# A change to a kernel

A Trainium2 kernel in raw Bass. Each change is traced through the code before it is run; then its result is given, and at the end why.

## The inputs

From the reference program:

~~~python
D_MODEL = 1024
BATCH = 1
SEQ = 1024
DEPTH = 2
DEC_BATCH = 1
DEC_SEQ = 64
PAST_LEN = 1024
CHUNK = 64
Q_BLOCK = 128
FOX_HEADS = 8
FOX_HD = 64
FOX_W = FOX_HEADS * FOX_HD
FOX_SCALE = FOX_HD ** -0.5
SWA_HEADS = 8
SWA_KV_HEADS = 2
SWA_GROUP = SWA_HEADS // SWA_KV_HEADS
SWA_HD = 64
SWA_W = SWA_HEADS * SWA_HD
SWA_KV_W = SWA_KV_HEADS * SWA_HD
SWA_SCALE = SWA_HD ** -0.5
SWA_WINDOW = 128
SWA_BACK_CHUNKS = SWA_WINDOW // CHUNK
SWA_KEEP = SWA_WINDOW
MIX_W = FOX_W + SWA_W
IN_SPLITS = (FOX_W, 2 * FOX_W, 3 * FOX_W, 3 * FOX_W + FOX_HEADS, 3 * FOX_W + FOX_HEADS + SWA_W, 3 * FOX_W + FOX_HEADS + SWA_W + SWA_KV_W)
IN_COLS = 3 * FOX_W + FOX_HEADS + SWA_W + 2 * SWA_KV_W
N_MEM = 256
MEM_HEADS = 4
MEM_HD = 128
MEM_W = MEM_HEADS * MEM_HD
MEM_SCALE = MEM_HD ** -0.5
D_FF = 2816
CONV_W = 3
ROPE_THETA = 10000.0
EPS = 1e-6
NEG = -1e30
kernel_name = 'hymba_fox_swa_sink_convglu_stream_step'
~~~

The reference program's inputs, by name, type and shape:

~~~text
x_prompt: float32 [1, 1024, 1024]
x_sample: float32 [1, 64, 1024]
mem_prompt: float32 [1, 256, 1024]
cache_fox_k: float32 [2, 1, 1024, 8, 64]
cache_fox_v: float32 [2, 1, 1024, 8, 64]
cache_fox_logf: float32 [2, 1, 1024, 8]
cache_swa_k: float32 [2, 1, 128, 2, 64]
cache_swa_v: float32 [2, 1, 128, 2, 64]
cache_mem_k: float32 [2, 1, 256, 4, 128]
cache_mem_v: float32 [2, 1, 256, 4, 128]
state_conv: float32 [2, 1, 2, 2816]
ln_mix: float32 [2, 1024]
w_in: float32 [2, 1024, 2312]
b_f: float32 [2, 8]
swa_sinks: float32 [2, 8]
w_out: float32 [2, 1024, 1024]
ln_mem: float32 [2, 1024]
ln_memtok: float32 [2, 1024]
w_mq: float32 [2, 1024, 512]
w_mk: float32 [2, 1024, 512]
w_mv: float32 [2, 1024, 512]
w_mo: float32 [2, 512, 1024]
ln_ffn: float32 [2, 1024]
w_up: float32 [2, 1024, 5632]
w_conv: float32 [2, 3, 2816]
b_conv: float32 [2, 2816]
w_down: float32 [2, 2816, 1024]
ln_final: float32 [1024]
~~~

## The kernel

This version passes the check below. Parts that the changes do not touch are left out, as marked.

~~~python
from contextlib import ExitStack, contextmanager
import numpy as np
import concourse.bass as bass
from concourse import mybir
F32 = mybir.dt.float32
F32R = mybir.dt.float32r
ACT = mybir.ActivationFunctionType
ALU = mybir.AluOpType
ds = bass.ds
DEPTH, D, SEQ, DEC, PAST = 2, 1024, 1024, 64, 1024
T = SEQ + DEC
KT = D // 128
FOX_H, HD = 8, 64
SWA_H, SWA_KV = 8, 2
PAIRS = FOX_H // 2
MEM, MEM_H = 256, 4
FF = 2816
FT = FF // 128
NB = SEQ // 128
KEEP = 128
EPS = 1e-6
NEG = -1e30
CH = [(0, 384), (384, 768), (768, T)]
# ... lines 24 to 45 left out
    def at(self, kind, more=0, scale=1):
        value = self.n[kind] * scale + more
        for turn, per in self.loops:
            if per[kind]:
                value = turn * (per[kind] * scale) + value
        return value
# ... lines 52 to 65 left out
    def add(self, kind, k=1):
        self.n[kind] += k
# ... lines 68 to 74 left out
    before = dict(place.n)
# ... lines 76 to 78 left out
    place.n = dict(before)
# ... lines 80 to 83 left out
    place.n = {k: before[k] + turns * per[k] for k in before}
# ... lines 85 to 92 left out
def slab_places():
    where, at = {}, [0]
    def put(key, n):
        where[key] = [at[0] + j for j in range(n)]
        at[0] += n
    put("f", 2)
    for p in range(PAIRS):
        if p % 2 == 0:
            put(("k", p), 2)
            put(("q", p), 2)
        put(("ck", p), 2)
        put(("v", p), 2)
        put(("cv", p), 2)
        if p % 2 == 0:
# ... lines 107 to 113 stand in the diff
    for p in range(PAIRS):
        put(("win", p), 1)
# ... lines 116 to 122 stand in the diff
        put(("mv", m), 2)
    put(("mq", 0), 2)
    for m in range(MEM_H):
        put(("mem", m), 1)
        if m < MEM_H - 1:
# ... lines 128 to 136 left out
    put(("down", FT // 2 - 1), 4)
    assert at[0] + 2 == N_SLABS
    return where
def slab_order():
    order = ["f", ("k", 0), ("q", 0), ("v", 0)]
# ... lines 142 to 155 stand in the diff
        order += [(part, f) for f in (2 * g, 2 * g + 1) for part in ("gate", "val")]
        if g:
            order.append(("down", g - 1))
    order.append(("down", FT // 2 - 1))
    return order
# ... lines 161 to 166 left out
def encoder_step(nc, xT, memT, slabs, layer_c, final_c, clogf, swa_tail_k, swa_tail_v,
                 o_y, o_fk, o_fv, o_lf, o_sk, o_sv, o_mk, o_mv, o_cv, o_tk, o_tv):
    ctx = ExitStack()
    with ctx:
        def sem(name):
            return ctx.enter_context(nc.semaphore(name))
        at = [(nc.sbuf_base + 31) // 32 * 32]
        def here(name, shape, dt, offset):
            return nc.alloc_sbuf_tensor_at(name, shape, dt, offset=offset)
# ... lines 176 to 182 left out
        HH, HL = (sb(n, [128, KT, T], F32R) for n in ("HH", "HL"))
# ... lines 184 to 206 left out
        RC = sb("RC", [128, 3, 2])
        QSH, QSL = (sb(n, [128, 128], F32R) for n in ("QSH", "QSL"))
        U0 = at[0]
        QH, QL = (sb(n, [128, T], F32R) for n in ("QH", "QL"))
        KH0, VH0 = at[0], at[0] + 2 * 4 * T
        KH, KL = (sb(n, [128, T], F32R) for n in ("KH", "KL"))
        VH, VL = (sb(n, [128, 9 * 128], F32R) for n in ("VH", "VL"))
        T32 = sb("T32", [128, T])
        XR0 = at[0]
        XR = sb("XR", [128, 3, T])
        PR0 = at[0]
        PR = sb("PR", [128, 3, T])
        PT0 = at[0]
# ... lines 220 to 223 left out
        SQ = [here(f"SQ{i}", [128, T], F32, o) for i, o in enumerate((PR0, PR0 + 4 * T, PR0 + 8 * T, PT0 + 4 * T, XR0 + 8 * T))]
        SQS = len(SQ)
        SQ_MO = [here(f"SQM{i}", [128, T], F32, o)[:] for i, o in enumerate((KH0, KH0 + 4 * T, VH0, VH0 + 4 * 1152))] + [SQ[4][:]]
        SQ = [t[:] for t in SQ]
# ... lines 228 to 230 left out
        assert 4 * N_C8 <= 8 * T and XR0 + 4 * KT * MEM <= PR0
        causal = here("causal", [128, 128], F32, VH0)
        tail_mask = here("tail_mask", [128, DEC], F32, VH0 + 4 * 128)
        FZ = here("FZ", [8, T], F32, KH0)
        FA = here("FA", [8, T], F32, KH0 + 4 * T)
# ... lines 236 to 241 stand in the diff
        MH = here("MH", [128, KT, MEM], F32R, HH0 + MEM_AT)
        ML = here("ML", [128, KT, MEM], F32R, HH0 + 4 * T * KT + MEM_AT)
        PW = here("PW", [128, 3, 512], F32, PR0)
        RX = here("RX", [128, T], F32, PR0 + 4 * 1536)
        QLS, MQLS = (here(n, [128, T], F32, o)[:] for n, o in (("QLS", U0 + 4 * T), ("MQLS", XR0 + 4 * T)))
        GXH, GXL = here("GXH", [128, T], F32R, XR0 - 4 * T), here("GXL", [128, T], F32R, PR0 + 4 * 1536)
        MQH, MQL = (here(n, [128, T], F32R, XR0 + 4 * T * i) for i, n in enumerate(("MQH", "MQL")))
        QUERIES = [(QH, QL), (MQH, MQL)]
        G1H, G1L = (here(n, [128, 2, T], F32R, U0 + i * 8 * T) for i, n in enumerate(("G1H", "G1L")))
        GP = here("GP", [128, 2, T + 4], F32, U0 + 16 * T)
# ... lines 252 to 257 left out
        PS = ctx.enter_context(nc.psum_tensor("PS", [128, 8 * 512], F32))
# ... lines 259 to 270 left out
        x_in = [sem(f"x_in{i}") for i in range(KT)]
        ident_in, const_in, mem_in, const_ok, memset_ok = (sem(n) for n in ("ident_in", "const_in", "mem_in", "const_ok", "memset_ok"))
        raw_in = [sem(f"raw_in{i}") for i in range(4)]
        w_hi, w_ready, w_used = sem("w_hi"), sem("w_ready"), sem("w_used")
        full = [sem("full0"), sem("full1")]
        free = [sem("free0"), sem("free1")]
        third_free = sem("third_free")
        part_full = sem("part_full")
        g_full, g_free = sem("g_full"), sem("g_free")
        hi_done = sem("hi_done")
        act_self, dve_self = sem("act_self"), sem("dve_self")
        e_ready = sem("e_ready")
        p_ready = sem("p_ready")
        p_used = sem("p_used")
        pt_used = sem("pt_used")
        o_full, o_free = sem("o_full"), sem("o_free")
        t32_out = sem("t32_out")
        sq_ready, sq_used = sem("sq_ready"), sem("sq_used")
        msq_ready, msq_used, mstat_ready, rm_ready = (sem(n) for n in ("msq_ready", "msq_used", "mstat_ready", "rm_ready"))
# ... lines 290 to 297 stand in the diff
        k32_out = sem("k32_out")
        y_ready = sem("y_ready")
        block = ctx.enter_context(nc.Block())
        def bank(i):
# ... lines 302 to 305 left out
        def over_tile(place, op, last_reader=False):
            s = place.bank_set()
            for src, a, b in parts(s):
                ins = op(src, a, b)
                if last_reader:
                    ins.then_inc(third_free if a == 768 else free[s], 1)
# ... lines 312 to 314 left out
        def tile_parts(key, out):
            return [("tile", key, c, out) for c in range(len(CH))]
        def down_parts(key, rows):
            return [("down", key, m, c, rows) for m in range(KT) for c in range(len(CH))]
        def memory_parts():
            return [("memory", part, m) for part in ("mk", "mv") for m in range(MEM_H)]
        def quanta(part):
            return 2 if part[0] == "down" else KT
        def spread(parts, slots):
            out = [[], [], []]
            whole, part = parts[:-1], parts[-1]
            for gap, p in zip(slots, whole):
                out[gap].append((p, quanta(p), True))
            rest = slots[len(whole):]
            for j, gap in enumerate(rest):
                n = quanta(part) * (j + 1) // len(rest) - quanta(part) * j // len(rest)
                out[gap].append((part, n, j == len(rest) - 1))
            return out
        def fox_fill(pair):
            n = 13
            key, query = (("k", pair + 1), ("q", pair + 1)) if pair < PAIRS - 1 else ("wk", ("wq", 0))
            k, q = tile_parts(key, "T32"), tile_parts(query, "QL")
            fill = {n - 1: spread(k[:2], (0, 1, 2)), n: spread(k[2:] + q[:2], (0, 1, 2)), n + 1: spread(q[2:], (0, 1, 2))}
            if pair:
# ... lines 339 to 349 stand in the diff
            fill = {c - 1: spread(third[c:c + 1], (0, 1, 2)) for c in range(len(CH))}
            fill |= {c + 7: spread(fourth[c:c + 1], (0, 1, 2)) for c in range(len(CH))}
            return fill | {m + 13: spread(d[3 * m:3 * m + 3], (0, 1, 2)) for m in range(KT)}
        def ended(fill, s, gap):
# ... lines 354 to 363 left out
        def with_rows(steps, rows):
            for k, st in enumerate(steps):
                st["rows"], st["first"] = rows, k == 0
            return steps
        def fox_steps(pair):
            steps = []
            order = []
# ... lines 371 to 389 left out
            tiles = [(j * 128, 128) for j in range(PAST // 128)]
            steps.insert(0, dict(kind="fox_s", pair=pair, width=PAST + DEC, heads=1,
                              pieces=[("set", 0, 0, PAST, XR[:, 2, 0:PAST], big, None),
                                      ("group", 0, PAST, DEC, XR[:, 2, PAST:T], NM1, None)],
# ... lines 394 to 400 stand in the diff
                n = 128 if i == 0 else 256
                steps.append(dict(kind="swa", i=i, pair=pair, width=512, heads=2,
                                  pieces=[("set", 512 * h, 256 * h, n, band[:, 256 - n:256],
                                           NSK[:, 2 * pair + h:2 * pair + h + 1], 2 * pair + h) for h in range(2)],
                                  groups=[[(256 * h + 128 * j, 128) for j in range(n // 128) for h in range(2)]],
                                  plan=both(n // 128, max(0, i - 1)),
                                  outs=[(kv, 64, 128 * h, 64 * h, i * 128, 128) for h in range(2)], scale=FOX_SCALE))
            steps.insert(0, dict(kind="swa_s", pair=pair, width=KEEP + DEC, heads=1,
                              pieces=[("set", 0, 0, KEEP + DEC, zero[:].to_broadcast([128, KEEP + DEC]),
# ... lines 410 to 416 stand in the diff
            steps = [dict(kind="mem", i=i, head=head, width=2 * MEM, heads=2,
                          pieces=[("set", 512 * h, MEM * h, MEM, zero[:].to_broadcast([128, MEM]), big, None) for h in range(2)],
                          groups=[[(MEM * h + 128 * j, 128) for j in range(MEM // 128) for h in range(2)]],
                          plan=both(MEM // 128, head * 2),
# ... lines 421 to 426 left out
        V_GROUPS = [[0, 1, 2], [3, 4], [5, 6], [7, 8]]
# ... lines 428 to 433 left out
        def _(sp):
# ... lines 435 to 447 left out
            sp.dma_start(MR[:, :, :], memT).then_inc(mem_in, 16)
# ... lines 449 to 477 left out
        def _(pe0):
# ... lines 479 to 485 left out
            def mm(pe, *a, **k):
                ins = pe.matmul(*a, **k)
# ... lines 488 to 501 left out
            def at(s, c):
                return THIRD if c == 2 else s * 1024 + c * 512
# ... lines 504 to 516 left out
            def done(s):
                signal(full[s], now=True)
                filled = free[s], place.set_count(2)
# ... lines 520 to 532 left out
            def project(pe, key, xh, xl, chunks, fresh=None):
                s = claim(pe)
                for half in range(2):
                    slot = slab(pe, key)
                    for ks in ((0, 1), (2,), (3,)):
                        steps = []
                        for k in ks:
                            kt = half * 4 + k
                            if fresh is not None and k == ks[-1]:
                                pe.wait_ge(h_ready, place.at("ntile", fresh + kt + 1))
                            steps.append([(w[:, slot, k * 128:(k + 1) * 128], x[:, kt, :])
                                          for w, x in ((WH, xh), (WH, xl), (WL, xh))])
                        products(pe, s, steps, chunks, kt == 1, kt == KT - 1)
                    if half == 0:
                        signal(w_used, now=True)
                filled = done(s)
                signal(w_used)
                return filled
# ... lines 551 to 574 left out
            def down(pe, rows, keys):
                slots = None
                for m in range(KT):
                    s = claim(pe)
                    if m % 4 == 0:
                        slots = slab_pair(pe, keys[m // 4])
                    steps = [[(w[:, slots[r], (m % 4) * 128:(m % 4 + 1) * 128], x)
                              for w, x in ((WH, rows[r][0]), (WH, rows[r][1]), (WL, rows[r][0]))] for r in range(2)]
                    if m % 4 < 3:
                        products(pe, s, steps, CH, True, True)
                    else:
                        products(pe, s, steps[:1], CH, True, False)
                        signal(w_used, now=True)
                        products(pe, s, steps[1:], CH, False, True)
                    done(s)
                    if m % 4 == 3:
                        signal(w_used)
# ... lines 592 to 674 left out
            def value_tiles(pe, src, tiles_of, rows_of, filled):
                pe.wait_ge(*filled)
                for tiles in tiles_of:
                    wait_apart(pe, const_ok, 5, [(g_free, place.at("group", 1))])
                    b = 6 + place.n["group"] % 2
                    for j, tile in enumerate(tiles):
                        rows = rows_of(tile)
# ... lines 682 to 685 left out
            def value_hook(pe, filled):
                value_tiles(pe, T32, V_GROUPS, own_values, filled)
                held_groups[:] = [place.at("group", 2)] * len(held_groups)
            def scores(pe, st):
                s = claim(pe)
                o = s * 1024
                def product(out, width, lh, ll, rh, rl, mask=None):
                    for a, b, last in ((lh, rh, False), (lh, rl, False), (ll, rh, True)):
                        for c in range(0, width, 512):
                            e = min(width, c + 512)
                            mm(pe, PS[:, out + c:out + e], a, b[:, c:e], start=(a is lh and b is rh),
                               stop=last and not (mask is not None and e == width))
                    if mask is not None:
                        n = mask.shape[1]
                        mm(pe, PS[:, out + width - n:out + width], ident_r[:], mask[:], start=False, stop=True)
# ... lines 701 to 705 left out
                elif st["kind"] == "fox_s":
                    slots = slab_pair(pe, ("ck", st["pair"]))
                    for j in range(2):
                        product(o + 512 * j, 512, QSH[:], QSL[:], WH[:, slots[j], :], WL[:, slots[j], :])
# ... lines 710 to 724 stand in the diff
                    for b in range(2):
                        r = slice((2 * i + b) * 128, (2 * i + b + 1) * 128)
                        product(o + 512 * b, MEM, qh[:, r], ql[:, r], KH[:, h * MEM:(h + 1) * MEM], KL[:, h * MEM:(h + 1) * MEM])
                else:
                    slot = slab(pe, ("mem", st["head"]))
                    st["slot"] = slot
                    qh, ql = QUERIES[st["head"] % 2]
# ... lines 732 to 741 left out
            def transposes(pe, st, s):
                pe.wait_ge(p_ready, place.at("step", s + 1))
# ... lines 744 to 797 left out
            def attention(pe, steps, fill, hooks):
# ... lines 799 to 819 left out
            def own_values(tile):
                return 128 if tile < NB else DEC
            def layer(pe, l):
# ... lines 823 to 826 left out
                own = project(pe, ("v", 0), HH, HL, CH)
                for pair in range(PAIRS):
                    if pair == 0:
                        hooks = {0: lambda: value_hook(pe, own)}
                        if l == 0:
                            hooks[1] = lambda: mem_stat(pe)
# ... lines 833 to 851 stand in the diff
                attention(pe, mem_steps(), mem_fill(), {})
                pe.wait_ge(o_free, place.at("step", 1))
                down(pe, MEM_ROWS[2:], [("mo", 1, 0), ("mo", 1, 1)])
                def up(pe, f, fresh=None):
# ... lines 856 to 891 left out
        def _(act0):
# ... lines 893 to 895 left out
            def copy(act, out, in_):
                return act.activation(out, in_, ACT.Copy)
            def wait_own(act, ins):
                ins.then_inc(act_self, 1)
                place.add("self")
                act.wait_ge(act_self, place.at("self"))
            def hi(act, pieces):
                for out, in_ in pieces:
                    ins = copy(act, out, in_)
                ins.then_inc(hi_done, 1)
            def filled(act):
                wait_read(act, place)
                place.add("use")
                place.add("third")
            def parts_filled(act):
                act.wait_ge(third_free, place.at("third", 1))
# ... lines 912 to 919 left out
            def value_groups(act, groups, rows_of, first=0):
                for tiles in groups:
                    areas = group_areas([(0, rows_of(t)) for t in tiles])
                    group_hi(act, areas, VH[:, (first + tiles[0]) * 128:])
# ... lines 924 to 954 left out
            def memory_tile(act, kt):
                if kt == 0:
                    act.wait_ge(mem_in, place.at("layer", 32, 16))
                act.activation(MH[:, kt, :], MR[:, kt, :], ACT.Copy, scale=LC[0][:, C_TOK + kt:C_TOK + kt + 1]).then_inc(hi_done, 1)
            def attention(act, steps, fill, before, hooks):
# ... lines 960 to 966 left out
                for s in range(n + 3):
# ... lines 968 to 977 left out
                    if s < n:
# ... lines 979 to 984 left out
                        for h, (a, b) in enumerate(step_areas(st)):
# ... lines 986 to 990 left out
                            ins = act.activation(p, p, ACT.Exp,
                                                 bias=NM[:, s % 3, h:h + 1], scale=-1.0, accum_out=SM[:, s % 3, h:h + 1])
                        ins.then_inc(e_ready, 1)
                    if s >= 3:
                        act.wait_ge(o_full, place.at("step", s - 2))
# ... lines 996 to 1005 left out
            def down(act, gains=None, last=False, squares=SQ):
                for m in range(KT):
                    if gains is not None or last:
                        wait_read(act, place)
                        residual(act, m, gains, squares)
                    place.add("use")
# ... lines 1012 to 1021 stand in the diff
            for kt in range(KT):
                act0.wait_ge(x_in[kt], 16)
                residual(act0, kt, LC[0][:, C_MIX:C_MIX + KT], SQ)
            split_sums(act0)
            def layer(act, l):
# ... lines 1027 to 1037 left out
                act.wait_ge(lf_ready, place.at("layer", 1))
                act.dma_start(o_lf[l], FL[:]).then_inc(lf_out, 16)
                act.wait_ge(c_ready, place.at("layer", 1))
                act.dma_start(decays, C8[:]).then_inc(c_stored, 16)
                def biases(pair):
                    wait_all_read(act, place)
                    act.wait_ge(c_stored, place.at("layer", 16, 16))
                    act.wait_ge(lf_out, place.at("layer", 16, 16))
                    for h in range(2):
                        row = decays[pair * 2 + h:pair * 2 + h + 1, :]
                        act.dma_start(XR[:, h, 0:SEQ], row[:, 0:SEQ].to_broadcast([128, SEQ])).then_inc(bias_in, 16)
                        act.dma_start(XR[64 * h:64 * h + 64, 2, :], row[:, SEQ:N_C8].to_broadcast([64, T])).then_inc(bias_in, 16)
# ... lines 1050 to 1053 left out
                def trig():
                    wait_all_read(act, place)
                    act.dma_start(XR[:, 0, :], cos_t).then_inc(trig_in, 16)
                    act.dma_start(XR[:, 1, :], sin_t).then_inc(trig_in, 16)
# ... lines 1058 to 1065 left out
                for pair in range(PAIRS):
                    def own_values():
# ... lines 1068 to 1076 left out
                    hooks = {2: own_values} if pair else {0: own_values}
# ... lines 1078 to 1080 left out
                        hooks |= {n - 1: lambda: biases(pair + 1), n: lambda: keys(pair + 1, parts_filled)}
                        before[n + 2] = next_queries
                    else:
                        hooks[n - 1] = trig
                    attention(act, fox_steps(pair), fox_fill(pair), before, hooks)
# ... lines 1086 to 1131 stand in the diff
                                  src[:, 0:MEM_H * MEM].rearrange("p (h n) -> p h n", h=MEM_H)).then_inc(t32_out, 16)
                    place.add("store")
                hi(act, [(KH[:, 0:MEM_H * MEM], T32[:, 0:MEM_H * MEM])])
                value_groups(act, MEMORY_GROUPS, lambda t: 128)
                act.wait_ge(t32_out, place.at("store", 16, 16))
# ... lines 1137 to 1147 left out
                act.wait_ge(co_out, place.at("layer", 16, 16))
                act.wait_ge(t32_out, place.at("store", 16, 16))
                def gates(act, f, g):
                    for r in range(2):
                        act.wait_ge(conv_done, place.at("glu", r + 1))
                        copy(act, GP[:, r, SEQ + 2:SEQ + 4], LC[0][:, ds((f + r) * 2 + C_STATE, 2)]).then_inc(gate_ready, 1)
                        wait_read(act, place)
                        copy(act, CO[:, ds((f + r) * 4, 2)], GP[:, r, SEQ:SEQ + 2])
                        copy(act, CO[:, ds((f + r) * 4 + 2, 2)], GP[:, r, T + 2:T + 4]).then_inc(co_taken, 1)
# ... lines 1157 to 1184 left out
        def _(dve0):
# ... lines 1186 to 1204 left out
            def wait_own(dve, ins):
                ins.then_inc(dve_self, 1)
                place.add("self")
                dve.wait_ge(dve_self, place.at("self"))
            def lo(dve, pieces):
                dve.wait_ge(hi_done, place.at("hi", 1))
                place.add("hi")
                for out, in_, high in pieces:
                    ins = dve.tensor_tensor(out, in_, high.bitcast(F32), ALU.subtract)
                return ins
            def fill(dve, out, stored=True):
                if stored:
                    dve.wait_ge(t32_out, place.at("store", 16, 16))
                wait_full(dve, place)
                over_tile(place, lambda src, a, b: dve.tensor_tensor(like(out, a, b), src, like(R, a, b), ALU.mult),
                          last_reader=True)
                place.add("use")
            def part_out(dve, part):
                dve.wait_ge(part_full, place.at("part", 1))
                place.add("part")
                if part[0] == "tile":
                    _, _, c, out = part
                    a, b = CH[c]
                    if out == "T32":
                        dve.wait_ge(t32_out, place.at("store", 16, 16))
                    dve.tensor_tensor({"T32": T32[:], "QL": QLS}[out][:, a:b], PS[:, THIRD:THIRD + b - a], R[:, a:b], ALU.mult)\
# ... lines 1231 to 1235 left out
                else:
                    _, kind, m = part
                    if kind == "mk":
                        dve.wait_ge(t32_out, place.at("store", 16, 16))
# ... lines 1240 to 1245 left out
                    .then_inc(g_free, 1)
                place.add("group")
            def value_groups(dve, groups, rows_of, first=0):
                for tiles in groups:
# ... lines 1250 to 1258 stand in the diff
                ins.then_inc(attn_ready, 1)
                place.add("attn")
            def residual_lo(dve, m, gains):
                dve.wait_ge(hi_done, place.at("hi", 1))
                place.add("hi")
                dve.scalar_tensor_tensor(HL[:, m, :], XT[:, m, :], gains[:, m:m + 1], HH[:, m, :].bitcast(F32),
                                         ALU.mult, ALU.subtract).then_inc(h_ready, 1)
# ... lines 1266 to 1271 left out
            def split_sums(dve):
                lo(dve, [(SL[:], ACC[:], SH[:])]).then_inc(stat_ready, 1)
# ... lines 1274 to 1276 left out
            def memory_sums(dve):
# ... lines 1278 to 1282 left out
                lo(dve, [(MSL, MACC[:], MSH)]).then_inc(mstat_ready, 1)
            def memory_lo(dve, kt):
                dve.wait_ge(hi_done, place.at("hi", 1))
                place.add("hi")
                dve.scalar_tensor_tensor(ML[:, kt, :], MR[:, kt, :], LC[0][:, C_TOK + kt:C_TOK + kt + 1],
                                         MH[:, kt, :].bitcast(F32), ALU.mult, ALU.subtract).then_inc(h_ready, 1)
            def attention(dve, steps, fill, before, hooks):
# ... lines 1290 to 1293 left out
                def norm(j):
# ... lines 1295 to 1300 left out
                    for i, (a, b) in enumerate(step_areas(st)):
                        p = probs(st, k, a, b)
                        ins = dve.tensor_scalar(p, p, RC[:, k, i:i + 1], None, ALU.mult)
# ... lines 1304 to 1308 left out
                for s in range(n + 3):
                    if s < n:
# ... lines 1311 to 1320 left out
                        for j, (where, c, p, m, bias, start, _) in enumerate(st["pieces"]):
                            if where == "set":
                                src, sig = PS[:, o + c:o + c + m], free[place.bank_set()]
                            else:
# ... lines 1325 to 1327 left out
                                src, sig = PS[:, g:g + m], g_free
# ... lines 1329 to 1331 left out
                            ins = dve.tensor_tensor_reduce(probs(st, s % 3, p, p + m), src, bias, -st["scale"], start[:],
# ... lines 1333 to 1349 left out
                    if s >= 3:
                        high, low = steps[s - 3]["rows"]
                        lo(dve, [(low[g:g + k, t:t + m], PS[p:p + k, OUTS + c:OUTS + c + m], high[g:g + k, t:t + m])
                                 for p, k, c, g, t, m in steps[s - 3]["outs"]]).then_inc(o_free, 1)
# ... lines 1354 to 1359 left out
            def down(dve, gains=None, last=False, squares=SQ, between={}):
                for m in range(KT):
                    wait_full(dve, place)
                    over_tile(place, lambda src, a, b: dve.tensor_tensor(like(XT[:, m, :], a, b), src,
                                                                         like(XT[:, m, :], a, b), ALU.add), last_reader=True)
                    place.add("use")
                    if gains is not None and m >= 1:
                        residual_lo(dve, m - 1, gains)
                        if m in (4, 5):
                            add_squares(dve, m - 3, m - 3, squares)
                    if m in between:
                        between[m]()
                    if last and m >= 2:
                        add_squares(dve, m - 1, m - 1)
                if gains is not None:
                    residual_lo(dve, KT - 1, gains)
                    add_squares(dve, 3, KT - 1, squares)
                if last:
# ... lines 1378 to 1391 stand in the diff
            for kt in range(KT):
                dve0.wait_ge(x_in[kt], 16)
                residual_lo(dve0, kt, LC[0][:, C_MIX:C_MIX + KT])
                if kt > 1:
# ... lines 1396 to 1399 left out
            def layer(dve, l):
# ... lines 1401 to 1406 left out
                wait_own(dve, dve.tensor_scalar(NSK[:], LC[0][:, C_SINK:C_STATE], -1.0, None, ALU.mult))
                dve.wait_ge(ln_done, place.at("layer", 1))
                dve.scalar_tensor_tensor(FL[:], FZ[:], 0.0, FA[:], ALU.min, ALU.subtract).then_inc(lf_ready, 1)
                dve.wait_ge(lf_ready, place.at("layer", 1))
                dve.wait_ge(clf_in, place.at("layer", 16, 16))
                dve.tensor_tensor_scan(C8[:, 0:SEQ], one[0:8, :].to_broadcast([8, SEQ]), FL[:, 0:SEQ], 0.0, ALU.mult, ALU.add)
                wait_own(dve, dve.tensor_tensor_scan(C8[:, SEQ:SEQ + PAST], one[0:8, :].to_broadcast([8, PAST]), CLF[:], 0.0,
                                                     ALU.mult, ALU.add))
                wait_own(dve, dve.tensor_tensor_scan(C8[:, SEQ + PAST:N_C8], one[0:8, :].to_broadcast([8, DEC]), FL[:, SEQ:T],
                                                     C8[:, SEQ + PAST - 1:SEQ + PAST], ALU.mult, ALU.add))
                dve.tensor_scalar(C8[:], C8[:], -1.0 / FOX_SCALE, None, ALU.mult).then_inc(c_ready, 1)
                def keys():
                    wait_own(dve, lo(dve, [(KL[:], T32[:], KH[:])]))
                    place.add("store")
                def queries():
                    wait_own(dve, lo(dve, [(QL[:], QLS, QH[:])]))
                    sample_queries(dve)
                def own_values():
# ... lines 1425 to 1433 left out
                for pair in range(PAIRS):
                    n = len(fox_steps(pair))
                    before = {2: lambda: place.add("store")} if pair else {}
                    hooks = {2: own_values} if pair else {0: own_values}
                    if l == 0 and pair == 0:
                        hooks[2] = lambda: place.add("use")
                    if pair < PAIRS - 1:
                        hooks[n] = keys
                        before[n + 2] = queries
# ... lines 1443 to 1478 stand in the diff
                down(dve, LC[0][:, C_MEM:C_MEM + KT])
                await_rms(dve)
                def memory_queries(head):
                    lo(dve, [(QUERIES[head % 2][1][:], QUERY_STAGE[head], QUERIES[head % 2][0][:])]).then_inc(attn_ready, 1)
# ... lines 1483 to 1490 left out
                for r in range(2):
                    ins = dve.memset(GP[:, r, 0:2], 0.0)
                wait_own(dve, ins)
                await_rms(dve)
                def gates(dve, f, g):
                    for r in range(2):
# ... lines 1497 to 1503 left out
                        dve.tensor_tensor(GP[:, r, 2:770].rearrange("p (c n) -> p c n", c=2), parts(s)[1][0],
                                          like(R, 0, 768), ALU.mult).then_inc(free[s], 1)
# ... lines 1506 to 1548 left out
def _layer_slabs(x, l):
    w_in = x["w_in"][l]
    fox = FOX_H * HD
# ... lines 1552 to 1569 left out
    def window_queries(p):
        return [_in_blocks(w_in[:, s0 + p * 128:s0 + (p + 1) * 128])] if p < PAIRS else []
# ... lines 1572 to 1574 left out
        kt = sk[:, p // 2].T
# ... lines 1576 to 1587 left out
        mk, mv = x["cache_mem_k"][l, 0, :, m], x["cache_mem_v"][l, 0, :, m]
# ... lines 1589 to 1615 left out
    c.append(np.repeat(sinks.reshape(PAIRS, 2).T, 64, axis=0))
# ... lines 1617 to 1667 left out
~~~

## The check

Each version is built for the chip and then run in the instruction-level simulator with its race detector on. The run must end, and the outputs must be finite and agree with the reference within bounds. A version can fail by a data race, a semaphore race, a deadlock, NaN or inf, wrong values, a read of memory that it has not written, or a refusal by the build. The simulator fills memory that was never written with NaN and refuses most reads of bytes that still belong to an earlier tile. The race detector takes semaphore waits and drains, with what follows from them, as order. Queue order serves between TensorE's matmuls and transposes, except in the row-tile case below; on another engine it does not order a compute instruction's write after an earlier compute instruction's read, whatever the distance. It also counts as data races, when nothing orders them, two engines on one PSUM bank and 32-partition quadrant, reads included; two matmuls from different row tiles of one tiling mode into one bank and quadrant; and two Pool instructions in which different Q7 cores both read or both write the same 16 partitions, the cores being counted from each operand's start partition. A wait on an engine's compute instruction covers its earlier compute instructions. Most reads of SBUF or PSUM bytes last written under another tensor's name are refused, padding included.

## Change 1, to the kernel above

~~~diff
--- before.py
+++ after.py
@@ -107,7 +107,8 @@
             put(("k", p + 1), 2)
             put(("q", p + 1), 2)
         else:
-            put(("out", p // 2), 4)
+            put(("out", p // 2, 0), 2)
+            put(("out", p // 2, 1), 2)
     put("wk", 2)
     put(("wq", 0), 2)
     put("wv", 2)
@@ -116,7 +117,8 @@
         if p < PAIRS - 1:
             put(("wq", p + 1), 2)
         if p % 2:
-            put(("out", 2 + p // 2), 4)
+            put(("out", 2 + p // 2, 0), 2)
+            put(("out", 2 + p // 2, 1), 2)
     for m in range(MEM_H):
         put(("mk", m), 2)
     for m in range(MEM_H):
@@ -142,14 +144,11 @@
     for p in range(PAIRS):
         order += [("ck", p), ("v", p), ("cv", p)] if p else [("ck", p), ("cv", p)]
         order += [("k", p + 1), ("q", p + 1)] if p < PAIRS - 1 else ["wk", ("wq", 0)]
-        if p % 2:
-            order.append(("out", p // 2))
-    order.append("wv")
-    for p in range(PAIRS):
-        order += [("wq", p + 1), ("win", p)] if p < PAIRS - 1 else [("win", p)]
         if p == 1:
-            order.append(("out", 2))
-    order += [("mk", m) for m in range(MEM_H)] + [("mv", m) for m in range(MEM_H)] + [("out", 3)]
+            order += [("out", 0, 0), ("out", 0, 1)]
+    order += [("wq", 1), ("wq", 2), ("wq", 3), "wv", ("win", 0), ("out", 1, 0), ("out", 1, 1), ("win", 1)]
+    order += [("mk", m) for m in range(MEM_H)] + [("mv", 0), ("win", 2), ("mv", 1), ("mv", 2), ("mv", 3)]
+    order += [("out", 2, 0), ("win", 3), ("out", 2, 1), ("out", 3, 0), ("out", 3, 1)]
     order += [("mq", 0), ("mq", 1), ("mq", 2), ("mem", 0), ("mem", 1), ("mq", 3), ("mem", 2), ("mo", 0, 0), ("mem", 3),
               ("mo", 0, 1), ("mo", 1, 0), ("mo", 1, 1)]
     for g in range(FT // 2):
@@ -236,6 +235,12 @@
         FL = here("FL", [8, T], F32, VH0)
         CLF = here("CLF", [8, PAST], F32, VH0 + 4 * 1152)
         C8 = here("C8", [8, N_C8], F32, PR0)
+        RXB = here("RXB", [128, T], F32, VH0)
+        STAGES = [here(f"ST{i}", [128, T], F32, o)[:] for i, o in enumerate((PR0, PT0, PT0 + 4 * T))]
+        KSH, KSL = (here(n, [128, 2, DEC], F32R, PR0 + 4 * (1536 + T) + 4 * i * 2 * DEC) for i, n in enumerate(("KSH", "KSL")))
+        XKH, XKL = HH[:, 0, :], HL[:, 0, :]
+        WINDOW_Q = [(QH[:], QL[:])] + [(HH[:, p, :], HL[:, p, :]) for p in range(1, PAIRS)]
+        WINDOW_ROWS = [(HH[:, p, :], HL[:, p, :]) for p in (4, 5)]
         G_ROWS = [(G0H[:, r, :], G0L[:, r, :]) for r in range(2)]
         MR = here("MR", [128, KT, MEM], F32, XR0)
         MEM_AT = 4 * T * (KT - MEM_TILES)
@@ -290,8 +295,9 @@
         stat_ready, stat_done, rms_ready, attn_ready = (sem(n) for n in ("stat_ready", "stat_done", "rms_ready", "attn_ready"))
         h_ready = sem("h_ready")
         lc_in, clf_in, ln_done, lf_ready, c_ready, c_stored, lf_out = (sem(n) for n in ("lc_in", "clf_in", "ln_done", "lf_ready", "c_ready", "c_stored", "lf_out"))
-        bias_in, trig_in, swap_in, roped = sem("bias_in"), sem("trig_in"), sem("swap_in"), sem("roped")
+        bias_in, trig_in, swap_in, roped = sem("bias_in"), sem("trig_in"), [sem("swap_in0"), sem("swap_in1")], sem("roped")
         co_taken = sem("co_taken")
+        low_keys, keys_ready = sem("low_keys"), sem("keys_ready")
         gate_ready, conv_done, silu_done, glu_ready = sem("gate_ready"), sem("conv_done"), sem("silu_done"), sem("glu_ready")
         co_out = sem("co_out")
         out_done = sem("out_done")
@@ -339,11 +345,15 @@
                 v = tile_parts(("v", pair), "T32")
                 fill |= {-1: spread(v[:1], (1, 2)), 0: spread(v[1:2], (0, 1, 2)), 1: spread(v[2:], (0, 1, 2))}
             return fill
-        def swa_fill(pair):
-            if pair < PAIRS - 1:
-                q = tile_parts(("wq", pair + 1), "T32")
-                return {s: spread(q[s + 1:s + 2], (0, 1, 2)) for s in range(-1, 2)}
-            return {4 + j: spread([part], (0, 1, 2)) for j, part in enumerate(memory_parts())}
+        def swa_fill():
+            fox, own = down_parts(("out", 1), G_ROWS), down_parts(("out", 2), WINDOW_ROWS)
+            memory = memory_parts()
+            fill = {s: spread(fox[2 * s + 2:2 * s + 4], (1, 2) if s < 0 else (0, 1, 2)) for s in range(-1, 11)}
+            fill |= {13 + j: spread(memory[j:j + 1], (0, 1, 2)) for j in range(4)}
+            fill |= {17 + j: [[(memory[4], 2, j == 3)], [], []] for j in range(4)}
+            fill |= {22 + j: spread(memory[5 + j:6 + j], (0, 1, 2)) for j in range(3)}
+            fill |= {25 + j: spread(own[3 * j:3 * j + 3], (0, 1, 2)) for j in range(4)}
+            return fill | {29 + j: spread(own[12 + 2 * j:14 + 2 * j], (0, 1, 2)) for j in range(6)}
         def mem_fill():
             third, fourth = (tile_parts(("mq", head), "T32") for head in (2, 3))
             d = down_parts(("mo", 0), G_ROWS)
@@ -394,7 +404,10 @@
                               groups=[tiles[0:4], tiles[4:8], [(PAST, DEC)]],
                               outs=[(64 * h, 64, 64 * h, 64 * h, SEQ, DEC) for h in range(2)], scale=FOX_SCALE))
             return with_rows(steps, G_ROWS[pair % 2])
-        def swa_steps(pair):
+        def swa_steps():
+            rows = WINDOW_ROWS + G_ROWS
+            return [st for pair in range(PAIRS) for st in with_rows(pair_steps(pair), rows[pair])]
+        def pair_steps(pair):
             steps = []
             kv = 64 * (pair // 2)
             for i in range(NB):
@@ -410,7 +423,7 @@
                                        NSK[:, SWA_H + pair:SWA_H + pair + 1], SWA_H + pair)],
                               groups=[[(0, 128), (128, DEC)]],
                               outs=[(kv, 64, 64 * h, 64 * h, SEQ, DEC) for h in range(2)], scale=FOX_SCALE))
-            return with_rows(steps, G_ROWS[pair % 2])
+            return steps
         def mem_steps():
             return [st for head in range(MEM_H) for st in with_rows(head_steps(head), MEM_ROWS[head])]
         def head_steps(head):
@@ -710,15 +723,18 @@
                 elif st["kind"] == "swa":
                     i = st["i"]
                     a = max(0, i - 1) * 128
+                    qh, ql = WINDOW_Q[st["pair"]]
                     for h in range(2):
                         r = slice(64 * h, 64 * h + 64)
-                        product(o + 512 * h, (i + 1) * 128 - a, QH[r, i * 128:(i + 1) * 128], QL[r, i * 128:(i + 1) * 128],
-                                KH[r, a:(i + 1) * 128], KL[r, a:(i + 1) * 128])
+                        kh, kl = (KH, KL) if h == st["pair"] // 2 else (XKH, XKL)
+                        product(o + 512 * h, (i + 1) * 128 - a, qh[r, i * 128:(i + 1) * 128], ql[r, i * 128:(i + 1) * 128],
+                                kh[r, a:(i + 1) * 128], kl[r, a:(i + 1) * 128])
                 elif st["kind"] == "swa_s":
                     slot = slab(pe, ("win", st["pair"]))
                     st["slot"] = slot
                     product(o, KEEP, QSH[:], QSL[:], WH[:, slot, 0:KEEP], WL[:, slot, 0:KEEP])
-                    product(o + KEEP, DEC, QSH[:], QSL[:], KH[:, SEQ:T], KL[:, SEQ:T])
+                    kv = st["pair"] // 2
+                    product(o + KEEP, DEC, QSH[:], QSL[:], KSH[:, kv, :], KSL[:, kv, :])
                 elif st["kind"] == "mem":
                     i, h = st["i"], st["head"]
                     qh, ql = QUERIES[h % 2]
@@ -833,19 +849,19 @@
                     else:
                         hooks = {2: lambda: value_hook(pe, (third_free, place.at("third", 1)))}
                     attention(pe, fox_steps(pair), fox_fill(pair), hooks)
-                    if pair % 2:
-                        pe.wait_ge(o_free, place.at("step", 1))
-                        down(pe, G_ROWS, [("out", pair // 2)] * 2)
-                own = project(pe, "wv", HH, HL, CH)
-                for pair in range(PAIRS):
-                    attention(pe, swa_steps(pair), swa_fill(pair), {} if pair else {-1: lambda: value_hook(pe, own)})
                     if pair == 1:
                         pe.wait_ge(o_free, place.at("step", 1))
-                        down(pe, G_ROWS, [("out", 2)] * 2)
+                        down(pe, G_ROWS, [("out", 0, 0), ("out", 0, 1)])
+                for pair in range(1, PAIRS):
+                    project(pe, ("wq", pair), HH, HL, CH)
+                own = project(pe, "wv", HH, HL, CH)
+                pe.wait_ge(o_free, place.at("step", 1))
+                pe.wait_ge(keys_ready, place.at("layer", 1))
+                attention(pe, swa_steps(), swa_fill(), {-1: lambda: value_hook(pe, own)})
                 place.add("ntile", KT)
                 value_tiles(pe, RX, MEMORY_GROUPS, lambda tile: 128, (third_free, place.at("third", 1)))
                 pe.wait_ge(o_free, place.at("step", 1))
-                down(pe, G_ROWS, [("out", 3)] * 2)
+                down(pe, G_ROWS, [("out", 3, 0), ("out", 3, 1)])
                 project(pe, ("mq", 0), HH, HL, CH, fresh=0)
                 place.add("ntile", KT)
                 project_late(pe, ("mq", 1))
@@ -1012,10 +1028,10 @@
                     place.add("third")
                 if gains is not None or last:
                     split_sums(act)
-            def rope_swap(act, base, quarters=range(4)):
-                for g in quarters:
+            def rope_swap(act, base, k):
+                for g in range(4):
                     p, w = 32 * g, 32 * (g ^ 1)
-                    act.dma_start(RX[p:p + 32, :], base[w:w + 32, :]).then_inc(swap_in, 16)
+                    act.dma_start((RX, RXB)[k][p:p + 32, :], base[w:w + 32, :]).then_inc(swap_in[k], 16)
             LC = [LCS[:, 0, :]]
             act0.wait_ge(lc_in, 16)
             act0.wait_ge(memset_ok, 4)
@@ -1086,46 +1102,39 @@
                     if pair == 1:
                         down(act)
                 parts_filled(act)
-                rope_swap(act, T32)
-                place.add("rope")
-                act.wait_ge(roped, place.at("rope"))
+                rope_swap(act, T32, 0)
+                rope_swap(act, QLS, 1)
+                act.wait_ge(roped, place.at("rope", 1))
                 act.dma_start(o_sk[l], XR[:, 2, SEQ - KEEP:T]).then_inc(k32_out, 16)
-                def window_keys(pair):
-                    act.wait_ge(t32_out, place.at("store", 16, 16))
-                    act.wait_ge(roped, place.at("rope"))
-                    g = 64 * (pair // 2)
-                    copy(act, T32[0:64, :], XR[g:g + 64, 2, :])
-                    wait_own(act, copy(act, T32[64:128, :], XR[g:g + 64, 2, :]))
-                    hi(act, [(KH[:], T32[:])])
-                def window_queries(pair):
-                    if pair % 2 == 0 and pair:
-                        window_keys(pair)
-                    act.wait_ge(roped, place.at("rope"))
-                    hi(act, [(QH[:], RX[:])])
-                    if pair == PAIRS - 1:
-                        act.wait_ge(k32_out, place.at("layer", 16, 16))
-                        act.dma_start(MR[:, :, :], memT).then_inc(mem_in, 16)
-                rope_swap(act, QLS)
-                window_keys(0)
-                place.add("rope")
-                window_queries(0)
-                down(act)
+                hi(act, [(KH[:], XR[:, 2, :])])
+                act.wait_ge(roped, place.at("rope", 2))
+                hi(act, [(QH[:], QLS)])
+                filled(act)
+                rope_swap(act, STAGES[0], 0)
+                filled(act)
+                rope_swap(act, STAGES[1], 1)
+                filled(act)
+                act.wait_ge(roped, place.at("rope", 3))
+                rope_swap(act, STAGES[2], 0)
+                act.wait_ge(low_keys, place.at("layer", 1))
+                for out, src, own in ((XKH, KH, KSH), (XKL, KL, KSL)):
+                    for h in range(2):
+                        r, other = slice(64 * h, 64 * h + 64), slice(64 - 64 * h, 128 - 64 * h)
+                        copy(act, out[r], src[other, :])
+                        for kv in range(2):
+                            ins = copy(act, own[r, kv, :], src[64 * kv:64 * kv + 64, SEQ:T])
+                ins.then_inc(keys_ready, 1)
+                for p in range(1, PAIRS):
+                    act.wait_ge(roped, place.at("rope", 2 + p))
+                    hi(act, [(WINDOW_Q[p][0], STAGES[p - 1])])
+                place.add("rope", PAIRS + 1)
                 filled(act)
                 store_t32(act, o_sv[l], SEQ - KEEP, T)
-                def next_base():
-                    parts_filled(act)
-                    place.add("rope")
-                    rope_swap(act, T32, (0, 1))
-                for pair in range(PAIRS):
-                    if pair < PAIRS - 1:
-                        hooks = {2: next_base, 3: lambda: rope_swap(act, T32, (2, 3)), NB: lambda: window_queries(pair + 1)}
-                    else:
-                        hooks = {s: lambda s=s: [memory_tile(act, kt) for kt in (2 * s, 2 * s + 1)] for s in range(KT // 2)}
-                    if pair == 0:
-                        hooks[-1] = lambda: value_groups(act, V_GROUPS, lambda t: 128 if t < NB else DEC)
-                    attention(act, swa_steps(pair), swa_fill(pair), {}, hooks)
-                    if pair == 1:
-                        down(act)
+                act.wait_ge(k32_out, place.at("layer", 16, 16))
+                act.dma_start(MR[:, :, :], memT).then_inc(mem_in, 16)
+                hooks = {3 + kt: lambda kt=kt: memory_tile(act, kt) for kt in range(KT)}
+                hooks[-1] = lambda: value_groups(act, V_GROUPS, lambda t: 128 if t < NB else DEC)
+                attention(act, swa_steps(), swa_fill(), {}, hooks)
                 parts_filled(act)
                 for out, src in ((o_mk, T32), (o_mv, RX)):
                     act.dma_start(out[l * MEM_H:(l + 1) * MEM_H].rearrange("h p n -> p h n"),
@@ -1250,9 +1259,9 @@
                     areas = group_areas([(0, rows_of(t)) for t in tiles])
                     c = (first + tiles[0]) * 128
                     group_lo(dve, areas, VL[:, c:], VH[:, c:])
-            def sample_queries(dve):
+            def sample_queries(dve, high=QH, low=QL):
                 wait_all_read(dve, place)
-                for out, src in ((QSH, QH), (QSL, QL)):
+                for out, src in ((QSH, high), (QSL, low)):
                     for h in range(2):
                         r = slice(64 * h, 64 * h + 64)
                         ins = dve.tensor_copy(out[r, r], src[r, SEQ:T].bitcast(F32))
@@ -1378,14 +1387,13 @@
                     add_squares(dve, KT - 1, KT - 1)
                 if gains is not None or last:
                     split_sums(dve)
-            def rope_product(dve, out, table):
+            def rope(dve, base, k, nth, out):
+                swapped = (RX, RXB)[k]
                 dve.wait_ge(trig_in, place.at("layer", 32, 32))
-                dve.wait_ge(swap_in, place.at("rope", 64, 64))
-                dve.tensor_tensor(out, out, XR[:, table, :], ALU.mult).then_inc(dve_self, 1)
-                place.add("self")
-            def rope_sum(dve, out, base):
-                dve.wait_ge(dve_self, place.at("self"))
-                dve.tensor_tensor(out, RX[:], base, ALU.add).then_inc(roped, 1)
+                dve.wait_ge(swap_in[k], place.at("layer", 64 * (nth + 1), 64 * (3 - k)))
+                dve.tensor_tensor(base, base, XR[:, 0, :], ALU.mult)
+                wait_own(dve, dve.tensor_tensor(swapped[:], swapped[:], XR[:, 1, :], ALU.mult))
+                dve.tensor_tensor(out, swapped[:], base, ALU.add).then_inc(roped, 1)
                 place.add("rope")
             LC = [LCS[:, 0, :]]
             dve0.wait_ge(lc_in, 16)
@@ -1443,36 +1451,31 @@
                     attention(dve, fox_steps(pair), fox_fill(pair), before, hooks)
                     if pair == 1:
                         down(dve)
-                def turn_keys():
-                    rope_product(dve, T32[:], 0)
-                    rope_product(dve, RX[:], 1)
-                    rope_sum(dve, XR[:, 2, :], T32[:])
-                def window_keys():
-                    wait_own(dve, lo(dve, [(KL[:], T32[:], KH[:])]))
-                def turn_queries():
-                    rope_product(dve, QLS, 0)
-                    rope_product(dve, RX[:], 1)
-                    rope_sum(dve, RX[:], QLS)
-                def window_queries(pair):
-                    if pair % 2 == 0 and pair:
-                        window_keys()
-                    dve.wait_ge(roped, place.at("rope"))
-                    wait_own(dve, lo(dve, [(QL[:], RX[:], QH[:])]))
-                    sample_queries(dve)
-                down(dve, between={0: turn_keys, 2: window_keys, 3: turn_queries, 4: lambda: window_queries(0)})
+                def low_queries(p):
+                    dve.wait_ge(roped, place.at("layer", 2 + p, PAIRS + 1))
+                    high, low = WINDOW_Q[p]
+                    return lo(dve, [(low, STAGES[p - 1], high)])
+                rope(dve, T32[:], 0, 0, XR[:, 2, :])
+                rope(dve, QLS, 1, 0, QLS)
+                lo(dve, [(KL[:], XR[:, 2, :], KH[:])]).then_inc(low_keys, 1)
+                wait_own(dve, lo(dve, [(QL[:], QLS, QH[:])]))
+                sample_queries(dve, *WINDOW_Q[0])
+                fill(dve, STAGES[0], stored=False)
+                rope(dve, STAGES[0], 0, 1, STAGES[0])
+                fill(dve, STAGES[1], stored=False)
+                rope(dve, STAGES[1], 1, 1, STAGES[1])
+                fill(dve, STAGES[2], stored=False)
+                low_queries(1)
+                rope(dve, STAGES[2], 0, 2, STAGES[2])
+                low_queries(2)
+                wait_own(dve, low_queries(3))
                 fill(dve, T32)
                 place.add("store")
-                for pair in range(PAIRS):
-                    if pair < PAIRS - 1:
-                        hooks = {4: lambda: rope_product(dve, T32[:], 0), 5: lambda: rope_product(dve, RX[:], 1),
-                                 6: lambda: rope_sum(dve, RX[:], T32[:]), NB: lambda: window_queries(pair + 1)}
-                    else:
-                        hooks = {s: lambda s=s: [memory_lo(dve, kt) for kt in (2 * s, 2 * s + 1)] for s in range(KT // 2)}
-                    if pair == 0:
-                        hooks[-1] = own_values
-                    attention(dve, swa_steps(pair), swa_fill(pair), {}, hooks)
-                    if pair == 1:
-                        down(dve)
+                hooks = {3 + kt: lambda kt=kt: memory_lo(dve, kt) for kt in range(KT)}
+                for p in range(1, PAIRS):
+                    hooks[9 * p - 6] = lambda p=p, then=hooks.get(9 * p - 6): [then and then(), sample_queries(dve, *WINDOW_Q[p])]
+                hooks[-1] = own_values
+                attention(dve, swa_steps(), swa_fill(), {}, hooks)
                 place.add("store", 2)
                 wait_own(dve, lo(dve, [(KL[:, 0:MEM_H * MEM], T32[:, 0:MEM_H * MEM], KH[:, 0:MEM_H * MEM])]))
                 value_groups(dve, MEMORY_GROUPS, lambda t: 128)
~~~

### Trace

1. Hunks in order.
 - `slab_places`/`slab_order`: each 4-slab "out" key becomes two 2-slab keys. The three remaining `wq` slabs and `wv` now precede `("win", 0)`.
 - Names: `RXB` at VH0, `STAGES` at PR0, PT0 and PT0+4T, `KSH/KSL` at PR0+4*(1536+T), `XKH/XKL` on tile 0 of HH/HL, `WINDOW_Q` on tiles 1..3, `WINDOW_ROWS` on tiles 4 and 5.
 - Semaphores: `swap_in` becomes a pair; `low_keys` and `keys_ready` are new.
 - `swa_fill`/`swa_steps`: one pipeline of 36 steps, with parts of out 1, memory and out 2 inside it.
 - Scores: per-pair queries, keys from KH or XKH, sample keys from KSH.
 - PE layer: `wq` 1..3, then `wv`, then one attention.
 - ACT: swaps, `hi`, XKH/KSH copies, stores, memory hooks.
 - DVE: `sample_queries` gains parameters, `rope` is new, and the layer body is rewritten.

2. Placement. T is 1088, so one tile is 4352 bytes. PR holds 13056 bytes. PW takes PR0..+6144, RX +6144..+10496, KSH/KSL +10496..+11520. STAGES[0] lies within PW's bytes. VH has 4608 bytes, so RXB fits. STAGES[2] ends at PT0+8T, where SQ[3] already ends. MH needs 8*256*4 = 8192 bytes at the end of HH; with `MEM_AT = 4 * T * (KT - MEM_TILES)` two tiles (8704 bytes) would suffice, leaving 4 and 5 free. The value of MEM_TILES is left out.

3. Swap semaphores. Each swap is four DMAs, 64 in all. On k=0 there are three swaps per layer (T32, STAGES[0], STAGES[2]), 192 in all. `place.at("layer", 64 * (nth + 1), 64 * (3 - k))` gives 64, 128, 192 in layer 0, and 192 more in layer 1. On k=1 there are two swaps: 64, 128, then +128. These counts agree.

4. `roped`. DVE calls `rope` five times. ACT waits for 1 (keys), 2 (QLS), 3 before reusing RX for STAGES[2], then 3, 4, 5, and adds PAIRS+1 = 5. DVE's `low_queries` waits for layer*5+2+p. They match.

5. Is RX refilled by DMA while DVE still reads it? The STAGES[0] swap follows the wait for roped 1, and the STAGES[2] swap follows `place.at("rope", 3)`. RXB's second swap follows roped 2. Inside `rope`, `wait_own` stands between the products and the sum, and completion of the second product covers the first. VH is rewritten in hook -1, after the wait for roped 5. These reuses are ordered.

6. STAGES[0] against PW. ACT's read of it ends in `hi_done`, for which DVE's `lo` waits. DVE's own reads are covered by `wait_own(dve, low_queries(3))`. Only then can a step write PW. No fault there.

7. QSH. The sample steps stand at 0, 9, 18, 27, and the hooks `9 * p - 6` fall at 3, 12, 21. Each rewrite comes well after the previous sample scores and before the next, with an `attn_ready` increment. The PE wait on `attn_ready` is among left-out lines.

8. HH as destination. Who still reads HH[:, 0..3, :] when XKH and WINDOW_Q are written? PE runs:
 `for pair in range(1, PAIRS): project(pe, ("wq", pair), HH, HL, CH)`
 `own = project(pe, "wv", HH, HL, CH)`
 The body of `project` reads `x[:, kt, :]` for kt 0..7, with x being HH and HL. Thus four projections, called q1, q2, q3 and v, read tiles 0..3 of both arrays, and v is the last reader.

9. ACT's writes. Its sequence is `filled(act)` and a swap (q1), `filled(act)` and a swap (q2), `filled(act)` (q3), the wait for roped 3, the STAGES[2] swap, `act.wait_ge(low_keys, ...)`, then `copy(act, out[r], src[other, :])` with out = XKH = HH[:, 0, :]. The fourth `filled(act)`, the one for v, stands after these copies and after `hi(act, [(WINDOW_Q[p][0], STAGES[p - 1])])` for tiles 1..3.

10. Does any earlier wait imply that v is finished?
 - The third `filled` stands for DVE's drain of q3. That drain waits in `wait_full` for q3's accumulation, signalled by q3's `signal(full[s], now=True)`, before any v matmul is issued.
 - roped 3 comes from STAGES[0], that is from q1.
 - `low_keys` is raised after `lo(dve, [(KL[:], ...)])`, before DVE even drains q1.
 None is downstream of a v matmul. PE is in order, but q3's completion says nothing of a later v matmul. v can claim the set that q2's drain released.

11. DVE's writes show the same order. After `fill(dve, STAGES[2], stored=False)` it runs `low_queries(1)`, writing HL[:, 1, :], then tiles 2 and 3, and only afterwards `fill(dve, T32)`, the first DVE wait on v's full. roped 4 and 5 hang on the swaps of STAGES[1] and STAGES[2], i.e. on q2 and q3. HL[:, 1..3, :] is also written with no edge from v's reads.

12. Could v's reads be ordered through the later waits? `pe.wait_ge(keys_ready, ...)` stands after `own = project(...)`, so it orders ACT before the scores, not v before ACT. The old code had no such hazard: pairs reused QH/QL, and HH tiles 0..3 were not overwritten in the window phase. The bodies of `wait_read` and `wait_full` are left out; their uses in `filled` and `fill`, one per `place.add("use")`, tie them to the current use. The Trainium skill's overview states that engines are independent and that unsynced access to the same memory is a real hazard.

13. Nothing rules out an overlap in time either: after q3, PE goes on to v's 8 tiles, while ACT waits for nothing of v before writing tile 0. A late v read would take key data instead of activations, a secondary effect.

14. Remaining places. Out 1's parts, three chunks for each of eight m, go two per step from s=-1 to 10, while pair 2 first rewrites G_ROWS at step 18. Out 2 starts at 25, after pairs 0 and 1 end at step 17 plus the three-step tail. XKH's halves swap keys: rows 0:64 take KH[64:128], and the choice `h == st["pair"] // 2` selects KV head pair//2 on partitions 64h. Values look right.

15. Ranking. The one fault met is the unordered overwrite of HH[:, 0..3, :] by ACT and of HL by DVE against the `wv` projection's reads on PE. Missing order holds on every schedule in both layers, before any output is compared. The forecast is a data race.

Verdict before the run: it fails with a data race (chance of passing: 6 in 100).

### Result

The version failed with a data race.

~~~text
RaceCondition: Single-core race (core 0)
WRITE(HH_50) without proper synchronization with prior op READ(HH_50) which is PE instruction #3081, but this WRITE is only synchronized with PE instructions through #3076.
Prior Instruction I-7252 :  PE Matmult out=[dt.float32@PS_set:[[4096, 128], [1, 384]]] in=[dt.float32r@HH_50_set:[[8704, 128], [1, 384]], dt.float32r@WL_54_set:[[2048, 128], [1, 128]]] start_tensor_calc=False stop_tensor_calc=False tile_size=(128, 128) tile_position=(0, 0) 
Current Instruction I-20123 : ACT Activation wait:S[low_keys]>=1 out=[dt.float32r@HH_50_set:[[8704, 64], [1, 1088]]] in=[dt.float32r@KH_82_set+69632:[[1088, 64], [1, 1088]], 0, 1, 0] func=ActivationFunctionType.Copy 
~~~

## Trying a fix

Steps 8 to 11 found it: the READ is the `wv` projection's `WL` product on `HH[:, 0, :]`, PE #3081. ACT's XKH copy, waiting on `low_keys`, is synchronized only through #3076. The v drain and ACT's `filled` must precede both engines' overwrites.

~~~diff
--- before.py
+++ after.py
@@ -1117,4 +1117,5 @@
                 act.wait_ge(roped, place.at("rope", 3))
                 rope_swap(act, STAGES[2], 0)
+                filled(act)
                 act.wait_ge(low_keys, place.at("layer", 1))
                 for out, src, own in ((XKH, KH, KSH), (XKL, KL, KSL)):
@@ -1129,5 +1130,4 @@
                     hi(act, [(WINDOW_Q[p][0], STAGES[p - 1])])
                 place.add("rope", PAIRS + 1)
-                filled(act)
                 store_t32(act, o_sv[l], SEQ - KEEP, T)
                 act.wait_ge(k32_out, place.at("layer", 16, 16))
@@ -1466,10 +1466,10 @@
                 rope(dve, STAGES[1], 1, 1, STAGES[1])
                 fill(dve, STAGES[2], stored=False)
+                fill(dve, T32)
+                place.add("store")
                 low_queries(1)
                 rope(dve, STAGES[2], 0, 2, STAGES[2])
                 low_queries(2)
                 wait_own(dve, low_queries(3))
-                fill(dve, T32)
-                place.add("store")
                 hooks = {3 + kt: lambda kt=kt: memory_lo(dve, kt) for kt in range(KT)}
                 for p in range(1, PAIRS):
~~~

DVE waits for v's accumulation in `fill(dve, T32)` before writing `HL`, and ACT's `filled` likely waits for that drain before writing `HH`. Both moves are needed together, since `low_queries` waits for ACT's `hi`. The use, third and store totals stay the same, and T32's rope reads end before the earlier fill. Left-out waits on `attn_ready` or in the 36-step pipeline could still hide a second fault. Chance of passing: 75 in 100.

The patched version passed the check.

The pass confirms that draining `wv` before the writes to tiles 0..3 removes the reported race; it was not run on a chip. The patch cures the fault in ACT's writes to HH and HL and in DVE's to HL. It also holds back the KSH and KSL copies and DVE's `rope` of `STAGES[2]` until after `wv`, although none of these writes HH or HL and all could stand before the added waits. What `filled` waits for rests on the left-out `wait_read`. Neither engine's move was tested alone.

## Why change 1 failed

A buffer may be overwritten by another engine only once its last reader is known to have finished; a wait that only earlier readers' completion satisfies gives no such order, even when the reading engine works in program order. The rule is the check's; the Trainium skill's overview calls unsynced access by independent engines a real hazard. Before the change, the window queries and keys went to QH/QL and KH/KL, so tiles 0..3 were not overwritten in the window phase. A chip could feed key data into the value projection (not run).

The trace in hindsight. The forecast was right. Steps 8 to 11 decided it, and they hold. The result settles step 12's doubt over `wait_read` and `wait_full`: whatever their bodies, they gave no edge from the reported read to the write. Step 10's account of q3's signal and the free set rested partly on left-out bodies. Step 7's PE wait for `attn_ready` also lies in left-out lines. The DVE writes to HL in step 11 share the missing edge but were not reported; in the patched version they follow `fill(dve, T32)`.

To carry over. When a change puts new data into a buffer that a run of projections reads, find the last projection reading it and check that each writing engine has waited, directly or through another engine, for that one's last matmul on the buffer, not for an earlier projection's. A wait for its drain is one way to get this.
